# A change to a kernel

A Trainium2 kernel in raw Bass. Each change is traced through the code before it is run; then its result is given, and at the end why.

## The inputs

From the reference program:

~~~python
D_MODEL = 1024
BATCH = 1
SEQ = 256
DEPTH = 2
MEM_LEN = 256
HEAD_DIM = 64
EPS = 1e-6
A_WIDTH = D_MODEL // 2
A_HEADS = A_WIDTH // HEAD_DIM
MOBA_BLOCK = 256
MOBA_TOPK = 3
MOBA_QCHUNK = 64
B_HEADS = 4
B_VW = D_MODEL // 4
B_DV = B_VW // B_HEADS
B_DK = B_DV // 2
B_KW = B_HEADS * B_DK
GATE_RANK = 16
GATE_TEMP = 16.0
GLA_CHUNK = 64
M_WIDTH = D_MODEL // 4
M_HEADS = 4
M_DH = M_WIDTH // M_HEADS
IN_SPLITS = (A_WIDTH, A_WIDTH, A_WIDTH, A_WIDTH,
             B_KW, B_KW, B_VW, B_VW, GATE_RANK,
             M_WIDTH, M_WIDTH)
IN_PROJ = sum(IN_SPLITS)
CHUNK = 64
N_MIXERS = 2
D_FF = 256 * ((8 * D_MODEL // 3 + 255) // 256)
RMS_EPS = 1e-6
L2_EPS = 1e-6
SC_WIDTH = 3
GDN_HEAD_DIM = 128
GDN_K_HEADS = D_MODEL // 128
GDN_V_HEADS = 2 * GDN_K_HEADS
GDN_KEY_DIM = GDN_K_HEADS * GDN_HEAD_DIM
GDN_VAL_DIM = GDN_V_HEADS * GDN_HEAD_DIM
GDN_CONV_WIDTH = 4
GDN_CONV_DIM = 2 * GDN_KEY_DIM + GDN_VAL_DIM
GDN_IN_DIM = GDN_CONV_DIM + GDN_VAL_DIM + 2 * GDN_V_HEADS
def setup_inputs(seed=0):
    out = dict(first_inputs(seed))
    for name, value in second_inputs(seed + 1).items():
        if name != "x":
            out[name + "_2"] = value
    return out
def setup_inputs(seed=0):
    import zlib
    import numpy as np
    out = dict(_drawn_inputs(seed))
    spreads = {}
    factors = {'g_q_moba': 8.0,
     'g_k_moba': 8.0,
     'b_gate_up': 2.892,
     'g_gla_out': 5.729,
     'g_mem': 8.0,
     'g_q_mem': 8.0,
     'g_k_mem': 8.0,
     'gdn_dt_bias_2': 64.0,
     'gdn_norm_w_2': 35.909,
     'gdn_a_log_2': 8.0}
    for name, (base, spread) in spreads.items():
        noise = np.random.default_rng([zlib.crc32(name.encode()), seed]).standard_normal(out[name].shape)
        drawn = base * np.exp(spread * noise) if base else spread * noise
        out[name] = __import__('jax').numpy.asarray(drawn.astype(out[name].dtype))
    for name, factor in factors.items():
        out[name] = (out[name] * factor).astype(out[name].dtype)
    return out
~~~

## The kernel

This version passes the check below. Parts that the changes do not touch are left out, as marked.

~~~python
import math
import numpy as np
import concourse.bass as bass
from concourse import mybir
from contextlib import ExitStack
F32 = mybir.dt.float32
F32R = mybir.dt.float32r
BF16 = mybir.dt.bfloat16
U8 = mybir.dt.uint8
ACT = mybir.ActivationFunctionType
ALU = mybir.AluOpType
AX = mybir.AxisListType
P = 128
T = 256
TT = T // P
D = 1024
KT = D // P
EPS = 1e-6
RING = 4
SLOT = 2048
LEAD = 2
class Chain:
    def __init__(self, eng, sem):
        self.eng, self.sem, self.n = eng, sem, 0
    def mark(self, ins):
        self.n += 1
        ins.then_inc(self.sem, 1)
# ... lines 28 to 34 left out
        self.sem, self.base = sem, base
# ... lines 36 to 41 left out
        self.w_hi = self.sb("w_hi", [P, RING, SLOT], F32R)
# ... lines 43 to 46 left out
        self.w_lo = self.sb("w_lo", [P, RING, SLOT], F32R)
        self.x = self.sb("x", [P, TT, D])
        self.x_hi = self.sb("x_hi", [P, KT, T], F32R)
        self.x_lo = self.sb("x_lo", [P, KT, T], F32R)
        self.ident = self.sb("ident", [P, P])
# ... lines 52 to 65 left out
        self.A = [self.ps(f"A{i}") for i in range(4)]
        self.G = [self.ps(f"G{i}") for i in range(2)]
        self.M = [self.ps(f"M{i}") for i in range(2)]
        self.raw_full = [self.sem(f"raw_full{i}") for i in range(RING)]
        self.w_hi_ready = self.sem("w_hi_ready")
        self.w_lo_ready = self.sem("w_lo_ready")
        self.unit_used = self.sem("unit_used")
# ... lines 73 to 82 left out
        self.sizes = []
    def columns(self, ap, width=P, side=0):
# ... lines 85 to 90 left out
    def vectors(self, name, l, width=P):
# ... lines 92 to 96 left out
    def sb(self, name, shape, dt=F32):
        t = self.ctx.enter_context(self.nc.sbuf_tensor(self.prefix + name, shape, dt))
        size = {BF16: 2, U8: 1}.get(dt, 4) * math.prod(shape[1:])
        if size % 64:
            self.ctx.enter_context(self.nc.sbuf_tensor(self.prefix + name + "_end", [P, 64 - size % 64], U8))
        return t
# ... lines 103 to 109 left out
        sem, base = self.shared[name]
# ... lines 111 to 114 left out
class Walk:
    def __init__(self, net, eng, chain_sem=None):
        self.net, self.eng, self.u = net, eng, 0
        self.chain = Chain(eng, chain_sem) if chain_sem is not None else None
    def load(self, dst_dims, src):
        u, net = self.u, self.net
        if u >= RING:
            self.eng.wait_ge(net.unit_used, u - RING + 1)
        k, m = dst_dims[0], dst_dims[-1]
        for piece in range(2):
            if len(dst_dims) == 2:
                assert k % 2 == 0
                dst = net.raw[:, u % RING, piece * k * m // 2:(piece + 1) * k * m // 2]
                dst = dst.rearrange("p (k n) -> p k n", k=k // 2)
                part = src[:, piece * k // 2:(piece + 1) * k // 2, :]
            else:
                dst = net.raw[:, u % RING, 0:k * 2 * m].rearrange("p (k g n) -> p k g n", k=k, g=2)[:, :, piece, :]
                part = src[:, :, piece, :]
            self.eng.dma_start(dst, part).then_inc(net.raw_full[u % RING], 16)
        self.u += 1
    def split_hi(self, half=None):
        net, v, act = self.net, self.u, self.eng
# ... lines 137 to 141 left out
        act.wait_ge(net.raw_full[v % RING], 32 * (v // RING + 1))
        if v >= RING:
            act.wait_ge(net.unit_used, v - RING + 1)
        ins = act.activation(net.w_hi[:, v % RING, part], net.raw[:, v % RING, part], ACT.Copy)
        if half != 0:
            ins.then_inc(net.w_hi_ready, 1)
    def split_lo(self, half=None):
        net, v, dve = self.net, self.u, self.eng
# ... lines 150 to 155 left out
        ins = dve.tensor_tensor(net.w_lo[:, v % RING, part], net.raw[:, v % RING, part],
                                net.w_hi[:, v % RING, part].bitcast(F32), ALU.subtract)
        if half != 0:
            ins.then_inc(net.w_lo_ready, 1)
    def piece(self, u, x_hi, x_lo, k0, nk, width, pieces, tt, c, ks, out, start, stop):
        net, pe = self.net, self.eng
        n = nk * pieces * width
        assert net.sizes[u] == n, (u, net.sizes[u], n)
        hi = net.w_hi[:, u % RING, 0:n].rearrange("p (k c n) -> p k c n", k=nk, c=pieces)
        lo = net.w_lo[:, u % RING, 0:n].rearrange("p (k c n) -> p k c n", k=nk, c=pieces)
# ... lines 166 to 172 left out
    def unit(self, x_hi, x_lo, k0, nk, width, banks, start, stop, pieces=1, quarter=None, ahead=0):
        net, u, pe = self.net, self.u + ahead, self.eng
        if not quarter:
            pe.wait_ge(net.w_lo_ready, u + 1)
        for tt in range(TT) if quarter is None else [quarter // 2]:
            for c in range(pieces):
                ks = range(nk) if quarter is None else range(quarter % 2 * nk // 2, (quarter % 2 + 1) * nk // 2)
# ... lines 180 to 185 stand in the diff
        net, pe = self.net, self.eng
        for tt in range(TT):
            for h in range(2):
                pe.wait_ge(*pre.lo(pre.groups.index((tt, h)) + 1))
                for q in range(2):
                    if pre.joined and (tt, h, q) in ((0, 1, 0), (0, 1, 1)):
                        pre.turn(pe, 2 + q)
                    self.unit(net.x_hi, net.x_lo, 4 * h, 4, 512, banks, h == 0, h == 1, quarter=2 * tt + q,
                              ahead=h if tt == 0 else 0)
    def last_units(self, post, parts):
        net, pe = self.net, self.eng
        u = self.u
        for tt in range(TT):
            for n, (x_hi, x_lo, k0, ready) in enumerate(parts):
                if tt == 0:
                    pe.wait_ge(net.w_lo_ready, u + n + 1)
                    if ready is not None:
                        pe.wait_ge(*ready)
                for c in range(2):
# ... lines 205 to 208 left out
                    if n == len(parts) - 1 and tt == 1 and post.then is not None:
                        if c == 1:
                            mm.then_inc(net.unit_used, 1)
                        post.then.turn(pe, c)
                if tt == 1 and (n < len(parts) - 1 or post.then is None):
                    mm.then_inc(net.unit_used, 1)
        self.u += len(parts)
class Pre:
    def __init__(self, net, name, g, before, x=None, x_hi=None, x_lo=None):
        self.net, self.g = net, g
# ... lines 219 to 226 left out
        self.hi = net.shared_sem("pre_x_hi", 4)
        self.lo = net.shared_sem("pre_x_lo", 4)
        self.r_ready = net.shared_sem("pre_r", 1)
        self.x = net.x if x is None else x
        self.x_hi = net.x_hi if x_hi is None else x_hi
        self.x_lo = net.x_lo if x_lo is None else x_lo
        self.banks = [net.G[0], net.G[1], net.M[0], net.M[1]]
    def part(self, m, n):
        tt, h = self.groups[n]
        return m[:, 4 * h:4 * h + 4, tt * P:(tt + 1) * P]
    def turn(self, pe, n):
        tt, h = self.groups[n]
# ... lines 239 to 258 left out
        tt, h = self.groups[n]
# ... lines 260 to 283 left out
        act, net = w.eng, self.net
        for tt in range(TT):
# ... lines 286 to 295 left out
        self.net, self.g_row, self.scale, self.brow_free = net, g_row, scale, brow_free
# ... lines 297 to 299 left out
        self.r_ready = net.shared_sem("post_r", 2)
# ... lines 301 to 307 left out
        act, net = w.eng, self.net
# ... lines 309 to 315 left out
        act, net = w.eng, self.net
# ... lines 317 to 338 left out
        dve, net = w.eng, self.net
# ... lines 340 to 362 left out
class Ffn:
    def __init__(self, net, name, w_gu, w_dn, pre_g, post_row, before, brow_free):
        self.net, self.w_gu, self.w_dn = net, w_gu, w_dn
# ... lines 366 to 394 left out
        for unit in self.order:
# ... lines 396 to 402 left out
    def banks(self, j):
# ... lines 404 to 409 left out
        net = self.net
# ... lines 411 to 414 left out
    def turn(self, w, j):
        net, pe = self.net, w.eng
        pe.wait_ge(*self.hidden(j + 1))
        bank = self.turn_bank(j)
# ... lines 419 to 424 left out
        net = self.net
# ... lines 426 to 428 left out
        net, pe = self.net, w.eng
# ... lines 430 to 482 left out
        net, dve = self.net, w.eng
        dve.wait_ge(net.unit_used, self.unit_end["g", j, 1])
        for tt in range(TT):
# ... lines 486 to 490 left out
        for tt in range(TT):
# ... lines 492 to 518 left out
HD = 64
HEADS_A, HEADS_M, HEADS_B = 8, 4, 4
DK_B = 32
RANK = 16
LEVELS = [64, 32, 16, 8, 4, 2, 1]
CLAMP = -43.0
CHUNKS = {"b": (2048, 512), "gb": (2560, 256), "rb": (2816, 16), "m": (2832, 512), "qa": (0, 512), "ka": (512, 512),
          "va": (1024, 512), "ga": (1536, 512)}
class Block:
    def __init__(self, net, name, l, dram, gain, before):
        self.net, self.l, self.x_before, self.name = net, l, (before[0] if l else None), name
# ... lines 530 to 535 left out
        self.before = before
# ... lines 537 to 577 left out
        self.evacs = [x[1] for x in self.steps if x[0] == "evac"]
# ... lines 579 to 585 left out
        self.evacuated = s("evacuated", 2 * len(self.evacs))
# ... lines 587 to 589 left out
        self.misc_done = s("misc_done", len(self.misc))
        self.misc_free = s("misc_free", len(self.misc))
# ... lines 592 to 606 left out
        self.u0 = len(net.sizes)
        for x in self.steps:
            if x[0] == "unit" and x[3] == "0":
                net.sizes.append(KT * CHUNKS[x[1]][1] if x[1] in ("gb", "rb") else 4 * 512)
            elif x[0] == "out" and x[3] == "0":
                net.sizes.append(4 * 512)
# ... lines 613 to 619 stand in the diff
        self.cat = net.sb("cat", [P, TT, D])
# ... lines 621 to 626 stand in the diff
        self.zb, self.soft_t = net.sb("zb", [P, T]), net.sb("soft_t", [P, T])
        self.decay = net.sb("decay", [P, T])
# ... lines 629 to 651 left out
        self.xpre = Pre(net, n, self.x_g, self.before)
        self.catT_hi = [net.x_hi, net.x_hi, self.mem_hi, self.mem_hi]
        self.catT_lo = [net.x_lo, net.x_lo, self.mem_lo, self.mem_lo]
    def misc_no(self, step):
        return self.misc.index(step)
# ... lines 657 to 660 left out
    def pool(self, pool):
        net = self.net
        if self.x_before is not None:
            pool.wait_ge(*self.prev.misc_done(len(self.misc)))
# ... lines 665 to 669 left out
    def sp(self, w):
        def cols(m, rows, at, width):
            return m[rows[0]:rows[1], at:at + width].rearrange("(k p) n -> p k n", p=P)
        for step in self.steps:
# ... lines 674 to 680 left out
            elif step[1] in ("gb", "rb"):
                at, width = CHUNKS[step[1]]
# ... lines 683 to 685 left out
    def pe(self, w):
        net, pe = self.net, w.eng
        ident = net.ident
        def take_misc(step):
# ... lines 690 to 692 left out
            elif n >= 2:
                pe.wait_ge(*self.misc_free(n - 1))
# ... lines 695 to 706 left out
        for step in self.steps:
# ... lines 708 to 713 left out
            elif kind == "xpre":
                pe.wait_ge(*self.mempre.gained(4))
                self.xpre.pe(pe)
            elif kind == "unit":
# ... lines 718 to 724 stand in the diff
                banks = [[net.A[i % 3]], [net.A[(i + 1) % 3]]]
# ... lines 726 to 734 stand in the diff
            elif kind == "turn":
                y = step[1]
                bank = take_misc(step)
                if y == "qkb":
# ... lines 739 to 746 stand in the diff
                    first = 2 * int(y[2]) if len(y) == 3 else 0
                    parts = [src[:, :, (first + q) * P:(first + q + 1) * P] for q in range(2)]
                for q, part in enumerate(parts):
                    rows = part.shape[2]
                    for tt in range(TT):
                        mm = pe.transpose(bank[0:rows, q * T + tt * P:q * T + (tt + 1) * P],
                                          part[:, tt, :], ident[:, :])
                mm.then_inc(self.misc_done.sem, 1)
            elif kind == "z":
                bank = take_misc(step)
                pe.wait_ge(*self.misc_free(self.misc_no(("turn", "rb")) + 1))
                pe.wait_ge(*self.small_loaded(32))
                pe.matmul(bank[:, 0:T], self.w_gate[:, :], self.rbT[:, :], start=True, stop=True)\
                  .then_inc(self.misc_done.sem, 1)
            elif kind == "level":
# ... lines 762 to 779 left out
                else:
                    for t in range(TT):
                        tok = slice(t * P, (t + 1) * P)
# ... lines 783 to 798 left out
            elif kind == "score":
                n = int(step[1])
                bank = take_g(step)
                if n < HEADS_A:
                    pe.wait_ge(*self.misc_free(self.misc_no(("turn", "qa1")) + 1))
                    pe.wait_ge(*self.misc_free(self.misc_no(("turn", "ka1")) + 1))
# ... lines 805 to 826 left out
            elif kind == "pv":
                n = int(step[1])
                i = self.item_no(n)
                pe.wait_ge(*self.misc_free(self.misc_no(("pturn", step[1])) + 1))
# ... lines 831 to 836 left out
                if n < HEADS_A:
                    pe.wait_ge(*self.evacuated(2 * self.evacs.index("va") + 2))
# ... lines 839 to 849 left out
            elif kind == "cturn":
# ... lines 851 to 858 left out
                mm.then_inc(self.misc_done.sem, 1)
            elif kind == "out":
                c, h, q = (int(x) for x in step[1:4])
                if h == 1:
                    pe.wait_ge(*self.cat_lo(2))
                    if q == 0:
                        pe.wait_ge(*self.evacuated(2 * len(self.evacs)))
# ... lines 866 to 873 left out
    def act(self, w):
        net, act = self.net, w.eng
        for step in self.steps:
# ... lines 877 to 881 left out
            elif kind == "rms":
                self.mempre.act_r(w, self.r_mem)
                self.xpre.act_r(w)
            elif kind == "hi":
                w.split_hi(int(step[1]))
            elif kind == "evac":
                c = step[1]
                i = 2 * self.evacs.index(c)
# ... lines 890 to 897 stand in the diff
                    act.activation(self.y[c][:, tt, :], net.A[(i + tt) % 3][:, 0:width], ACT.Copy,
                                   scale=r[:, tt:tt + 1]).then_inc(self.evacuated.sem, 1)
            elif kind == "norm1":
# ... lines 901 to 903 left out
                w.chain(act.activation(self.ssh[:, i, 0:n], self.ssh[:, i, 0:n], ACT.Ln,
                                       scale=1.0 / HD, bias=EPS))
# ... lines 906 to 911 stand in the diff
                if kind == "cturn":
                    g = int(step[1])
                    act.activation(self.catT_hi[g][:, 2 * g:2 * g + 2, :], bank[:, :], ACT.Copy)\
                       .then_inc(self.misc_free.sem, 1)
                    continue
                if kind == "pturn":
                    n = int(step[1])
                    width = (3 if n < HEADS_A else 4) * P
                    ins = act.activation(self.PT[:, self.item_no(n) % 2, 0:width], bank[:, 0:width], ACT.Copy)
                elif kind == "z":
                    ins = act.activation(self.zb[:, :], bank[:, 0:T], ACT.Identity, bias=self.b_gate)
# ... lines 923 to 930 stand in the diff
                    first = 2 * int(y[2]) if len(y) == 3 else 0
                    ins = act.activation(dst[:, first:first + 2, :], bank[:, :], ACT.Copy,
                                         scale=self.head_g[y[0:2]])
                ins.then_inc(self.misc_free.sem, 1)
            elif kind == "decay":
                act.wait_ge(*self.misc_free(self.misc_no(("z",)) + 1))
# ... lines 937 to 944 left out
            elif kind == "gate1":
# ... lines 946 to 949 left out
                if step[1] != "a":
                    w.chain.sync()
                    w.chain(act.activation(g, g, ACT.Ln, bias=1.0))
                    act.activation(g, g, ACT.Exp, scale=-1.0).then_inc(self.sigm.sem, 1)
            elif kind in ("gate_ln", "gate_exp"):
# ... lines 955 to 958 left out
                else:
                    act.activation(g, g, ACT.Exp, scale=-1.0).then_inc(self.sigm.sem, 1)
# ... lines 961 to 978 left out
        for step in self.steps:
# ... lines 980 to 983 left out
    def dve(self, w):
        net, dve = self.net, w.eng
        w.chain.mark(dve.memset(self.ones[:, :], 1.0))
        w.chain(dve.memset(self.att[:, :, :, :], 0.0))
        for step in self.steps:
# ... lines 989 to 995 left out
            elif kind == "norm1":
# ... lines 997 to 1000 left out
                if y != "gla":
                    c = {"mk": "mem", "qm": "m"}.get(y, y)
                    dve.wait_ge(*self.evacuated(2 * self.evacs.index(c) + 2))
# ... lines 1004 to 1010 left out
            elif kind == "norm2":
# ... lines 1012 to 1015 left out
                for tt in range(TT):
                    s = src[:, tt, :].rearrange("p (h d) -> p h d", d=HD)
                    r = self.ssh[:, i, tt * heads:(tt + 1) * heads].unsqueeze(2).to_broadcast([P, heads, HD])
                    ins = dve.tensor_tensor(s, s, r, ALU.mult)
# ... lines 1020 to 1025 stand in the diff
                w.chain(dve.scalar_tensor_tensor(out=self.soft_t[:, :], in0=self.zb[:, :], scalar=0.0,
                                                 in1=self.soft_t[:, :], op0=ALU.min, op1=ALU.subtract))
                w.chain(dve.tensor_tensor_scan(self.decay[:, :], self.ones[:, :], self.soft_t[:, :], 0.0,
                                               ALU.mult, ALU.add))
# ... lines 1030 to 1037 left out
            elif kind == "spread":
                dve.wait_ge(*self.b_exp(1))
                dve.wait_ge(*self.misc_free(self.misc_no(("turn", "qkb")) + 1))
# ... lines 1041 to 1046 left out
            elif kind == "gate1":
                y, g = self.gate_src[step[1]]
                c = {"b": "gb", "m": "m", "a": "ga"}[step[1]]
                dve.wait_ge(*self.evacuated(2 * self.evacs.index(c) + 2))
# ... lines 1051 to 1151 left out
class Conv:
    def __init__(self, net, name, dram, gain, before, brow_free):
        self.net = net
# ... lines 1155 to 1161 left out
        self.width = taps.shape[0]
# ... lines 1163 to 1191 left out
    def banks(self, n):
        A = self.net.A
        return (A[0], A[1]) if n % 2 == 0 else (A[2], A[3])
    def pe(self, w):
        net, pe = self.net, w.eng
        if not self.pre.joined:
            self.pre.pe(pe)
        for step in self.steps:
# ... lines 1200 to 1213 left out
            elif kind in ("turncv", "turnb"):
                half = int(step[1])
                src, banks, sem, ready = (self.cvs, net.G, self.cv_turned, self.cv) if kind == "turncv" \
# ... lines 1217 to 1236 left out
    def act(self, w):
        net, act = self.net, w.eng
        if not self.pre.joined:
            self.pre.act(w)
        for step in self.steps:
# ... lines 1242 to 1259 left out
            elif kind == "turncv":
                half = int(step[1])
                for pair in range(2):
# ... lines 1263 to 1265 left out
                    for kk in range(2):
                        k = 4 * half + 2 * pair + kk
                        at = (self.width - 1) * KT + k
                        ins = act.activation(self.t[:, 2 * pair + kk, :],
                                             net.G[pair][:, kk * T:(kk + 1) * T], ACT.Copy,
                                             scale=self.taps[:, at:at + 1])
# ... lines 1272 to 1284 left out
        net, dve = self.net, w.eng
        if not self.pre.joined:
            self.pre.dve(w)
        for step in self.steps:
# ... lines 1289 to 1336 left out
NQ = 4
class Gdn:
    def __init__(self, net, name, dram, gain, before, brow_free):
        self.net, self.name = net, name
# ... lines 1341 to 1347 left out
        self.width, self.ctiles = taps.shape[0], taps.shape[1] // P
# ... lines 1349 to 1351 left out
        self.evacuated = s("evacuated")
        self.ba = {x: s(f"ba_{x}") for x in ("act", "dve", "pe")}
        self.a3_pe = s("a3_written")
        self.a3_act = s("a3_read_act")
# ... lines 1356 to 1375 left out
        self.o_sq, self.o_r, self.o_ready = s("o_sq"), s("o_r"), s("o_ready")
# ... lines 1377 to 1380 left out
        for c in self.chunks:
            net.sizes += [KT * 32] if c == "ba" else [4 * 512] * 2
        net.sizes += [4 * 512] * 8
        self.post.end = len(net.sizes)
        self.steps = [tuple(x.split(":")) for x in self.schedule()]
        self.evacs = [x[1] for x in self.steps if x[0] == "evac"]
        self.silus = [x[1] for x in self.steps if x[0] == "silu" and x[2] == "0"]
# ... lines 1388 to 1394 stand in the diff
        z = [c for c in self.chunks if c[0] == "z"]
        def add_core(i):
# ... lines 1397 to 1403 left out
        def quarter(unit, extras):
            steps.append(unit)
            if extras and extras[0].startswith("evac"):
                steps.append(extras.pop(0))
            core()
# ... lines 1409 to 1415 stand in the diff
        turned_at = {(10, 2): ["ot:0"], (10, 4): ["ot:1"], (11, 1): ["ot:2"], (11, 2): ["ot:3"]}
        for n, c in enumerate(conv + z):
            if n == 0:
                continue
            slots = [[] for _ in range(2 * NQ)]
# ... lines 1421 to 1427 stand in the diff
                    slots[1], slots[2] = [f"vt:{two}:0"], [f"vt:{two}:1"]
                else:
                    slots[1:4] = [f"l2:{two}"], [f"norm:{two}:0"], [f"norm:{two}:1"]
# ... lines 1431 to 1464 left out
    def u_of(self, c):
        return self.u[:, [x for x in self.evacs if x != "ba"].index(c) % 2]
    def tensors(self, net):
# ... lines 1468 to 1471 left out
        self.yba = net.sb("gd_ba", [P, TT, 32])
# ... lines 1473 to 1480 left out
        self.before = net.sb("gd_before", [P, P])
# ... lines 1482 to 1486 left out
            o_hi, o_lo = (net.sb(f"gd_o_{n}", [P, GV // 2, T], F32R) for n in ("hi", "lo"))
# ... lines 1488 to 1491 left out
        self.QK = [self.QK_all[g // 4][:, 4 * (g % 4):4 * (g % 4) + 4, :] for g in range(GH)]
        self.MT = [self.MT_all[g // 4][:, 4 * (g % 4):4 * (g % 4) + 4, :] for g in range(GH)]
# ... lines 1494 to 1499 stand in the diff
        self.vn = self.X
        self.S = self.MT
        self.qs = self.Tm
    def pool(self, pool):
        net = self.net
        self.post.pool(pool)
        for dst, src in zip((self.a_row, self.dt_row, self.n_row), self.rows_dram):
# ... lines 1507 to 1516 left out
        def masked(m, g, lev):
            return pool.tensor_tensor(m, self.MT[g], net.level_f[:, lev, :].unsqueeze(1).to_broadcast([P, 4, P]),
                                      ALU.mult).then_inc(self.c_pool[g % 2].sem, 1)
        def solve(half):
            D, inv = self.D, self.D_inv
# ... lines 1522 to 1535 left out
        for step in self.steps:
# ... lines 1537 to 1554 left out
        sem, per = {"pe": (self.c_pe, 12), "act": (self.c_act, 8), "dve": (self.c_dve, 6),
                    "pool": (self.c_pool, 4)}[engine]
# ... lines 1557 to 1570 left out
    def a3_take(self, eng, step):
        n = self.a3.index(step)
        if n:
            kinds = [x[0] if x[0] == "ot" else "dve" if x[0] in ("conv", "qk") else "act" for x in self.a3[:n]]
            sem = {"dve": self.a3_dve, "act": self.a3_act, "ot": self.o_lo_ready}[kinds[-1]]
            eng.wait_ge(*sem(kinds.count(kinds[-1])))
        return self.net.A[3]
    def a3_ready(self, eng, step):
        eng.wait_ge(*self.a3_pe(self.a3.index(step) + 1))
    def pe(self, w):
        net, pe = self.net, w.eng
        ident = net.ident
        if not self.pre.joined:
            self.pre.pe(pe)
        for step in self.steps:
            kind = step[0]
            if kind == "first":
                w.first_units(self.pre, [[net.A[0]], [net.A[1]]])
            elif kind == "unit":
# ... lines 1590 to 1604 stand in the diff
                    for t in range(TT):
                        mm = pe.matmul(bank[:, t * GV:(t + 1) * GV], self.tri[:, :], self.g[:, t, :],
                                       start=True, stop=True)
                    mm.then_inc(self.a3_pe.sem, 1)
                elif step[1] == "2":
                    bank = self.a3_take(pe, step)
                    pe.matmul(bank[:, T:T + GV], ident[:, P - 1:P].to_broadcast([P, P]), self.G[:, 0, :],
                              start=True, stop=True).then_inc(self.a3_pe.sem, 1)
            elif kind == "conv":
                c, part = step[1], int(step[2])
                bank = self.a3_take(pe, step)
                pe.wait_ge(*self.evacuated(2 * self.evacs.index(c) + 2))
# ... lines 1617 to 1622 left out
                mm.then_inc(self.a3_pe.sem, 1)
            elif kind == "norm":
# ... lines 1625 to 1627 left out
                pe.matmul(bank[:, :], self.ones[:, :],
                          self.sg[:, 2 * part:2 * part + 2, :].rearrange("p k t -> p (k t)"),
                          start=True, stop=True).then_inc(self.a3_pe.sem, 1)
            elif kind == "kk":
# ... lines 1632 to 1634 left out
                pe.wait_ge(*self.ba["act"](2))
# ... lines 1636 to 1646 left out
            elif kind == "qk":
# ... lines 1648 to 1656 left out
                mm.then_inc(self.a3_pe.sem, 1)
            elif kind == "vt":
# ... lines 1659 to 1663 left out
                mm.then_inc(self.a3_pe.sem, 1)
# ... lines 1665 to 1695 left out
    def core_pe(self, pe, g, x):
        net = self.net
# ... lines 1698 to 1732 left out
        elif x == "p0":
            pe.wait_ge(*dve(3))
            pe.wait_ge(*self.a3_act(self.vt_read(g)))
# ... lines 1736 to 1764 left out
        step = ("vt", f"v{g // 2}", "1")
        n = self.a3.index(step)
        return len([x for x in self.a3[:n + 1] if x[0] not in ("conv", "qk", "ot")])
    def act(self, w):
        net, act = self.net, w.eng
        if not self.pre.joined:
            self.pre.act(w)
        for step in self.steps:
            kind = step[0]
            if kind == "first":
                w.split_hi()
                self.pre.act_r(w)
                act.wait_ge(*self.pre.r_ready(1))
                w.split_hi()
            elif kind in ("unit", "out"):
                if int(step[-1]) < 2:
                    w.split_hi(int(step[-1]))
            elif kind == "evac":
                c = step[1]
# ... lines 1784 to 1800 stand in the diff
                    w.chain(act.activation(self.beta[:, :, :], self.beta[:, :, :], ACT.Ln, bias=1.0))
                    w.chain(act.activation(self.beta[:, :, :], self.beta[:, :, :], ACT.Exp, scale=-1.0))
                    w.chain(act.activation(self.tb[:, :, :], self.g[:, :, :], ACT.Abs))
                    w.chain(act.activation(self.tb[:, :, :], self.tb[:, :, :], ACT.Exp, scale=-1.0))
                    w.chain.mark(act.activation(self.tb[:, :, :], self.tb[:, :, :], ACT.Ln, bias=1.0))
                    act.activation(self.a_row[:, :], self.a_row[:, :], ACT.Exp).then_inc(sem.sem, 1)
                elif step[1] == "1":
# ... lines 1808 to 1814 stand in the diff
                    self.a3_ready(act, step)
                    act.activation(self.tail[:, :], net.A[3][:, T:T + GV], ACT.Copy).then_inc(self.a3_act.sem, 1)
                elif step[1] == "3":
                    act.wait_ge(*self.ba["dve"](3))
                    act.activation(self.tail[:, :], self.tail[:, :], ACT.Exp).then_inc(sem.sem, 1)
            elif kind == "conv":
# ... lines 1821 to 1823 left out
                if n and part == 0:
                    before = self.silus[n - 1]
                    if before[0] == "v":
                        act.wait_ge(*self.a3_act(self.act_reads(("vt", before, "1"))))
# ... lines 1828 to 1846 left out
            elif kind == "norm":
                self.a3_ready(act, step)
                half = self.sg[:, 2 * int(step[2]):2 * int(step[2]) + 2, :].rearrange("p k t -> p (k t)")
                act.activation(half, net.A[3][:, :], ACT.Ln, bias=EPS).then_inc(self.a3_act.sem, 1)
                act.wait_ge(*self.a3_act(self.act_reads(step)))
                act.activation(half, half, ACT.Exp, scale=-0.5).then_inc(self.rsq.sem, 1)
# ... lines 1853 to 1916 left out
    def act_reads(self, step):
        n = self.a3.index(step)
        return len([x for x in self.a3[:n + 1] if x[0] not in ("conv", "qk", "ot")])
    def ctile(self, c):
        return {"q": 0, "k": GH, "v": 2 * GH}[c[0]] + 4 * int(c[1])
    def core_act(self, w, g, x):
        net, act = self.net, w.eng
# ... lines 1924 to 1935 left out
        elif x == "p0":
            act.wait_ge(*pe(8))
            w.chain.mark(act.activation(self.kn[:, i, :], bg[:, tile(2)], ACT.Copy))
            for j in range(2):
                h = 2 * g + j
                ins = act.activation(self.vn[i][:, j, :], bg[:, tile(j)], ACT.Copy,
                                     scale=self.beta[:, 0, h:h + 1])
# ... lines 1943 to 1946 left out
        elif x == "p2":
            act.wait_ge(*pe(10))
            act.wait_ge(*dve(5))
            for j in range(2):
                h = 2 * g + j
                ins = act.activation(self.qs[i][:, j, :], bg[:, tile(2 + j)], ACT.Copy,
                                     scale=self.eG[:, 1, h:h + 1])
        elif x == "p3":
            act.wait_ge(*pe(11))
            for j in range(2):
                h = 2 * g + j
                ins = act.activation(self.vn[i][:, 2 + j, :], bm[:, tile(j)], ACT.Copy,
                                     scale=self.beta[:, 1, h:h + 1])
# ... lines 1960 to 1962 left out
    def dve(self, w):
        net, dve = self.net, w.eng
        if not self.pre.joined:
            self.pre.dve(w)
        for step in self.steps:
# ... lines 1968 to 1971 left out
            elif kind in ("unit", "out"):
                if int(step[-1]) >= 2:
                    w.split_lo(int(step[-1]) - 2)
# ... lines 1975 to 1981 stand in the diff
                                      self.dt_row[:, :].unsqueeze(1).to_broadcast([P, TT, GV]), ALU.add)\
                       .then_inc(sem.sem, 1)
                    dve.wait_ge(*self.ba["act"](1))
# ... lines 1985 to 1992 left out
                elif step[1] == "2":
                    dve.wait_ge(*self.a3_act(self.act_reads(step)))
# ... lines 1995 to 2026 left out
            elif kind == "norm":
# ... lines 2028 to 2031 left out
                dst = (self.qT if c[0] == "q" else self.kT)[:, first:first + 2, :].rearrange("p k t -> p (k t)")
                dve.scalar_tensor_tensor(out=dst, in0=self.t[:, half, :].rearrange("p k t -> p (k t)"),
                                         scalar=P ** -0.5 if c[0] == "q" else 1.0,
                                         in1=self.sg[:, half, :].rearrange("p k t -> p (k t)"),
                                         op0=ALU.mult, op1=ALU.mult).then_inc(self.l2.sem, 1)
# ... lines 2037 to 2121 left out
        net, dve = self.net, w.eng
# ... lines 2123 to 2125 left out
        sem = self.c_dve[i]
# ... lines 2127 to 2167 left out
def program(nc, dram, out, only=None):
    with ExitStack() as ctx:
        net = Net(nc, ctx, dram)
        x_in, out_t = dram["x"][0].rearrange("(t p) d -> p t d", p=P), out[0].rearrange("(t p) d -> p t d", p=P)
        phases, before, brow_free = [], (net.x_in, 16, "columns"), None
# ... lines 2173 to 2310 left out
~~~

## The check

Each version is built for the chip and then run in the instruction-level simulator with its race detector on. The run must end, and the outputs must be finite and agree with the reference within bounds. A version can fail by a data race, a semaphore race, a deadlock, NaN or inf, wrong values, a read of memory that it has not written, or a refusal by the build. The simulator fills memory that was never written with NaN and refuses most reads of bytes that still belong to an earlier tile.

## Change 1, to the kernel above

~~~diff
--- before.py
+++ after.py
@@ -180,6 +180,22 @@
                 mm = self.piece(u, x_hi, x_lo, k0, nk, width, pieces, tt, c, ks, banks[tt][c][:, 0:width],
                                 start, stop)
         if quarter in (None, 3):
+            mm.then_inc(net.unit_used, 1)
+            self.u += 1
+    def turned_unit(self, x_hi, x_lo, nk, width, bank, quarter):
+        net, u, pe = self.net, self.u, self.eng
+        n = nk * width
+        assert net.sizes[u] == n, (u, net.sizes[u], n)
+        hi = net.w_hi[:, u % RING, 0:n].rearrange("p (k n) -> p k n", k=nk)
+        lo = net.w_lo[:, u % RING, 0:n].rearrange("p (k n) -> p k n", k=nk)
+        if quarter == 0:
+            pe.wait_ge(net.w_lo_ready, u + 1)
+        out = bank[0:width, 0:T]
+        for k in range(quarter * nk // 4, (quarter + 1) * nk // 4):
+            pe.matmul(out, hi[:, k, :], x_hi[:, k, :], start=k == 0, stop=False)
+            pe.matmul(out, lo[:, k, :], x_hi[:, k, :], start=False, stop=False)
+            mm = pe.matmul(out, hi[:, k, :], x_lo[:, k, :], start=False, stop=k == nk - 1)
+        if quarter == 3:
             mm.then_inc(net.unit_used, 1)
             self.u += 1
     def first_units(self, pre, banks):
@@ -613,7 +629,7 @@
         self.u_out = len(net.sizes) - 4
     def tensors(self, net):
         self.y = {c: net.sb(f"y_{c}", [P, TT, w]) for c, w in
-                  (("mem", 512), ("b", 512), ("gb", 256), ("rb", 16), ("m", 512), ("qa", 512),
+                  (("mem", 512), ("b", 512), ("gb", 256), ("m", 512), ("qa", 512),
                    ("ka", 512), ("va", 512))}
         self.y["ga"] = self.y["qa"]
         self.gate = net.sb("gate", [P, TT, D])
@@ -621,6 +637,7 @@
         self.qaT, self.kaT = net.sb("qaT", [P, 4, T]), net.sb("kaT", [P, 4, T])
         self.qmT, self.kmT = net.sb("qmT", [P, 2, T]), net.sb("kmT", [P, 2, T])
         self.qbT, self.kbT = net.sb("qbT", [P, T]), net.sb("kbT", [P, T])
+        self.y_rb = net.sb("y_rb", [RANK, T])
         self.rbT = net.sb("rbT", [RANK, T])
         self.w_gate = net.sb("w_gate", [RANK, P])
         self.g_gla = net.sb("g_gla", [P, HD])
@@ -718,7 +735,7 @@
                 c, h, q = step[1], int(step[2]), int(step[3])
                 i = 2 * self.evacs.index(c)
                 if h == 0 and q % 2 == 0:
-                    if i + q // 2 > 2:
+                    if i + q // 2 > 2 and (c != "rb" or q == 0):
                         pe.wait_ge(*self.evacuated(i + q // 2 - 2))
                     elif i + q == 0 and self.x_before is not None:
                         pe.wait_ge(*self.x_before(1))
@@ -726,9 +743,11 @@
                 if c == "mem":
                     pe.wait_ge(*self.mempre.lo(self.mempre.groups.index((q // 2, h)) + 1))
                     w.unit(self.mem_hi, self.mem_lo, 4 * h, 4, 512, banks, h == 0, h == 1, quarter=q)
-                elif c in ("gb", "rb"):
-                    if c == "rb" and q == 0:
+                elif c == "rb":
+                    if q == 0:
                         pe.wait_ge(*self.xpre.lo(4))
+                    w.turned_unit(net.x_hi, net.x_lo, KT, RANK, banks[0][0], q)
+                elif c == "gb":
                     w.unit(net.x_hi, net.x_lo, 0, KT, CHUNKS[c][1], banks, True, True, quarter=q)
                 else:
                     w.unit(net.x_hi, net.x_lo, 4 * h, 4, 512, banks, h == 0, h == 1, quarter=q)
@@ -739,8 +758,8 @@
                     pe.wait_ge(*self.evacuated(2 * self.evacs.index("b") + 2))
                     parts = [self.y["b"][:, :, 0:P], self.y["b"][:, :, P:2 * P]]
                 elif y == "rb":
-                    pe.wait_ge(*self.evacuated(2 * self.evacs.index("rb") + 2))
-                    parts = [self.y["rb"][:, :, :]]
+                    pe.wait_ge(*self.xpre.r_ready(1))
+                    parts = [net.r[:, :].unsqueeze(2).to_broadcast([P, TT, RANK])]
                 else:
                     src = self.src[y[0:2]][0]
                     pe.wait_ge(*self.normed(self.norms.index(y[0:2]) + 1))
@@ -890,8 +909,10 @@
                 act.wait_ge(net.unit_used, self.unit_end(c))
                 if c == "mem":
                     act.wait_ge(*self.xpre.r_ready(1))
-                elif c == "rb":
-                    act.wait_ge(*self.xpre.r_ready(1))
+                if c == "rb":
+                    act.activation(self.y_rb[:, :], net.A[i % 3][0:RANK, 0:T], ACT.Copy)\
+                       .then_inc(self.evacuated.sem, 2)
+                    continue
                 width = self.y[c].shape[2]
                 r = self.r_mem if c == "mem" else net.r
                 for tt in range(TT):
@@ -906,6 +927,8 @@
                 act.activation(self.ssh[:, i, 0:n], self.ssh[:, i, 0:n], ACT.Exp, scale=-0.5)\
                    .then_inc(self.rhead.sem, 1)
             elif kind in ("turn", "z", "pturn", "cturn"):
+                if step == ("turn", "rb"):
+                    continue
                 m = self.misc_no(step)
                 bank = net.M[m % 2]
                 act.wait_ge(*self.misc_done(m + 1))
@@ -923,8 +946,6 @@
                 elif step[1] == "qkb":
                     w.chain.mark(act.activation(self.qbT[:, :], bank[:, 0:T], ACT.Copy, scale=DK_B ** -0.5))
                     ins = act.activation(self.kbT[:, :], bank[:, T:2 * T], ACT.Copy)
-                elif step[1] == "rb":
-                    ins = act.activation(self.rbT[:, :], bank[0:RANK, 0:T], ACT.Copy)
                 else:
                     y = step[1]
                     dst = {"qa": self.qaT, "ka": self.kaT, "qm": self.qmT, "mk": self.kmT}[y[0:2]]
@@ -1020,6 +1041,12 @@
                     if tt == 0:
                         w.chain.mark(ins)
                 ins.then_inc(self.normed.sem, 1)
+            elif step == ("turn", "rb"):
+                m = self.misc_no(step)
+                dve.wait_ge(*self.evacuated(2 * self.evacs.index("rb") + 2))
+                dve.wait_ge(*self.misc_done(m + 1))
+                dve.tensor_tensor(self.rbT[:, :], self.y_rb[:, :], net.M[m % 2][0:RANK, 0:T], ALU.mult)\
+                   .then_inc(self.misc_free.sem, 1)
             elif kind == "decay":
                 dve.wait_ge(net.consts, net.masks_at)
                 dve.wait_ge(*self.soft(1))
@@ -1388,7 +1415,7 @@
         self.norms = [x for x in self.steps if x[0] == "norm"]
         self.l2s = [x[1] for x in self.steps if x[0] == "l2"]
         self.a3 = [x for x in self.steps if x[0] in ("conv", "norm", "vt", "ba", "qk", "ot")]
-        self.a3 = [x for x in self.a3 if (x[0] != "ba" or x[1] in "12") and (x[0] != "ot" or int(x[1]) < 4)]
+        self.a3 = [x for x in self.a3 if (x[0] != "ba" or x[1] in "t12") and (x[0] != "ot" or int(x[1]) < 4)]
     def schedule(self):
         steps, cores = [], [[], []]
         conv = [c for c in self.chunks if c[0] in "qkv"]
@@ -1409,7 +1436,7 @@
             steps.extend(extras)
         steps += ["first:k0", "evac:k0"]
         for q in range(NQ):
-            quarter(f"unit:ba:0:{q}", ["evac:ba", "ba:0"] if q == 3 else [])
+            quarter(f"unit:ba:0:{q}", ["evac:ba"] if q == 3 else [])
         blocks = {(3, 0): ["blocks:0"], (3, 3): ["gather:0"], (4, 2): ["solved:0"], (4, 5): ["spread:0"],
                   (4, 1): ["blocks:1"], (4, 4): ["gather:1"], (5, 3): ["solved:1"], (5, 6): ["spread:1"]}
         core_at = {(5, 2): 0, (6, 7): 1, (8, 4): 2, (9, 7): 3}
@@ -1421,7 +1448,7 @@
             one = conv[n - 1] if 1 <= n <= len(conv) else None
             two = conv[n - 2] if 2 <= n <= len(conv) + 1 else None
             if n == 1:
-                slots[3], slots[7] = ["ba:1"], ["ba:2", "ba:3"]
+                slots[0], slots[3], slots[7] = ["ba:t", "ba:0"], ["ba:1"], ["ba:2", "ba:3"]
             if two:
                 slots[0] = [f"silu:{two}:2"]
                 if two[0] == "v":
@@ -1494,6 +1521,7 @@
         self.ML, self.Tm, self.U, self.X = (
             [net.sb(f"gd_{n}{i}", [P, 4, P]) for i in range(2)] for n in ("ML", "T", "U", "X"))
         self.D, self.D_inv = net.sb("gd_D", [P, 16, 16]), net.sb("gd_Dinv", [P, 16, 16])
+        self.baT = self.D[0:32, :, :].rearrange("p r c -> p (r c)")
         self.D_part = net.sb("gd_Dpart", [P, 64])
         self.o_hi, self.o_lo = [o_hi, net.x_hi], [o_lo, net.x_lo]
         self.ot_banks = [net.A[3]] * 4 + [net.G[0], net.M[0], net.G[1], net.M[1]]
@@ -1590,15 +1618,22 @@
                 c, h, q = step[1], int(step[2]), int(step[3])
                 n = self.evacs.index(c)
                 i = 2 * n
-                if q % 2 == 0 and h == 0 and i + q // 2 > 2:
+                if q % 2 == 0 and h == 0 and i + q // 2 > 2 and (c, q) != ("ba", 2):
                     pe.wait_ge(*self.evacuated(i + q // 2 - 2))
                 banks = [[net.A[i % 3]], [net.A[(i + 1) % 3]]]
                 if c == "ba":
-                    w.unit(net.x_hi, net.x_lo, 0, KT, 32, banks, True, True, quarter=q)
+                    w.turned_unit(net.x_hi, net.x_lo, KT, 32, banks[0][0], q)
                 else:
                     w.unit(net.x_hi, net.x_lo, 4 * h, 4, 512, banks, h == 0, h == 1, quarter=q)
             elif kind == "ba":
-                if step[1] == "1":
+                if step[1] == "t":
+                    bank = self.a3_take(pe, step)
+                    pe.wait_ge(*self.evacuated(4))
+                    for t in range(TT):
+                        mm = pe.transpose(bank[:, t * 32:(t + 1) * 32], self.baT[:, t * P:(t + 1) * P],
+                                          ident[0:32, 0:32])
+                    mm.then_inc(self.a3_pe.sem, 1)
+                elif step[1] == "1":
                     bank = self.a3_take(pe, step)
                     pe.wait_ge(*self.ba["dve"](2))
                     pe.wait_ge(*self.masks(1))
@@ -1784,17 +1819,26 @@
                 n = self.evacs.index(c)
                 act.wait_ge(net.unit_used, self.u0 + (2 * n + 1 if n else 2))
                 if c == "ba":
-                    dst = self.yba
-                else:
-                    dst = self.u_of(c)
-                    if c[0] == "z" and int(c[1]) >= 2:
-                        act.wait_ge(*self.o_ready(int(c[1]) - 1))
+                    act.activation(self.baT, net.A[2 * n % 3][0:32, 0:T], ACT.Copy)\
+                       .then_inc(self.evacuated.sem, 2)
+                    continue
+                dst = self.u_of(c)
+                if c[0] == "z" and int(c[1]) >= 2:
+                    act.wait_ge(*self.o_ready(int(c[1]) - 1))
                 for tt in range(TT):
                     act.activation(dst[:, tt, :], net.A[(2 * n + tt) % 3][:, 0:dst.shape[2]], ACT.Copy,
                                    scale=net.r[:, tt:tt + 1]).then_inc(self.evacuated.sem, 1)
             elif kind == "ba":
                 sem = self.ba["act"]
-                if step[1] == "0":
+                if step[1] == "t":
+                    self.a3_ready(act, step)
+                    for t in range(TT):
+                        ins = act.activation(self.yba[:, t, :], net.A[3][:, t * 32:(t + 1) * 32], ACT.Copy,
+                                             scale=net.r[:, t:t + 1])
+                        if t == 0:
+                            w.chain.mark(ins)
+                    ins.then_inc(self.a3_act.sem, 1)
+                elif step[1] == "0":
                     act.wait_ge(*self.ba["dve"](1))
                     act.wait_ge(*self.small_loaded(48))
                     w.chain(act.activation(self.beta[:, :, :], self.beta[:, :, :], ACT.Exp, scale=-1.0))
@@ -1808,7 +1852,7 @@
                     self.a3_ready(act, step)
                     act.activation(self.G[:, :, :], net.A[3][:, 0:TT * GV].rearrange("p (t h) -> p t h", t=TT),
                                    ACT.Copy).then_inc(self.a3_act.sem, 1)
-                    act.wait_ge(*self.a3_act(1))
+                    act.wait_ge(*self.a3_act(self.act_reads(step)))
                     w.chain(act.activation(self.eG[:, :, :], self.G[:, :, :], ACT.Exp))
                     act.activation(self.neG[:, :, :], self.eG[:, :, :], ACT.Copy, scale=-1.0).then_inc(sem.sem, 1)
                 elif step[1] == "2":
@@ -1975,7 +2019,7 @@
             elif kind == "ba":
                 sem = self.ba["dve"]
                 if step[1] == "0":
-                    dve.wait_ge(*self.evacuated(4))
+                    dve.wait_ge(*self.a3_act(1))
                     dve.wait_ge(*self.small_loaded(48))
                     w.chain.mark(dve.tensor_scalar(self.beta[:, :, :], self.yba[:, :, 0:GV], CLAMP, None, ALU.max))
                     dve.tensor_tensor(self.g[:, :, :], self.yba[:, :, GV:2 * GV],
~~~

### Trace

1. Hunks in order.
 - `turned_unit`: weights stationary, x moving, out `bank[0:width, 0:T]`, `unit_used` +1 at quarter 3.
 - `y["rb"]` is dropped and `y_rb` [16, T] added.
 - Block PE unit: the `evacuated` wait for rb at q=2 is dropped; rb uses `banks[0][0]`.
 - `turn rb`: transposes a broadcast of `net.r` and waits on `xpre.r_ready(1)`.
 - ACT evac rb: one copy into `y_rb`, `evacuated` +2, no `r_ready` wait.
 - ACT skips `turn rb`; DVE multiplies into `rbT` and increments `misc_free`.
 - Gdn: `ba:t` joins `a3`, `ba:0` moves, `baT` is a view of `D`.
 - Gdn PE, ACT and DVE branches and `a3_act` counts follow.

2. `turned_unit`, ba: nk=8, width=32, n=256, and `net.sizes` holds `KT * 32` = 256. For rb n=128 = 8*16. Quarters cover k 0-1, 2-3, 4-5, 6-7. `start=k == 0` stands only on the first hi product, and stop on the last lo product at k=7. Stationary is [128,32] or [128,16], moving is [128,256], and output is [32,256] or [16,256] fp32, 1 KiB of a bank. The three products hi·hi, lo·hi and hi·lo match the split idea. No other group opens in that bank meanwhile. Legal and right.

3. Banks in Gdn. k0 has n=0 and banks A[0], A[1]; ba has i=2, so `banks[0][0]` is A[2] and ACT reads `net.A[2 * n % 3]` = A[2]. ba q=0 has 2>2 false, and A[2] has no earlier user in this phase. q=2 would have needed A[0], which is no longer written, so the dropped wait guards nothing. Next chunk i=4: q=0 takes A[1], waits `evacuated(2)`, k0 read out. q=2 takes A[2], waits `evacuated(3)`; the count goes 2 to 4 in one step, only after ba's copy. i=6: A[0], waits 4. Closed.

4. Same arithmetic in Block: rb at i waits `evacuated(i-2)`, which frees A[i%3] from item i-3. The next chunk waits i, then i+1; the second is met by the +2. Its bank is A[(i+3)%3] = A[i%3]. ACT alone increments `evacuated` in the printed lines. Is an increment of 2 on a compute instruction legal? The Trainium skill lists compute semaphores as stepping by 1 beside DMA's 16. It gives no refusal for a compute instruction with 2, and says for DMA that larger amounts are written. This stays a small risk.

5. Does dropping `r_ready` before evac rb expose `net.r`? The rb copy has no scale. Later chunks use `scale=r[...]` on ACT, which wrote r. Evac mem still waits `xpre.r_ready(1)`. Step order is left out, but mem is pipelined on `mempre.lo` groups and PE's `xpre` step waits on `mempre.gained(4)`, pointing to mem first. With mem first the wait is already taken on ACT. PE takes its own `xpre.r_ready(1)`.

6. `turn rb`: part is [P, TT, 16] with step 0; rows=16; transposes fill `bank[0:16, 0:128]` and `[0:16, 128:256]`. Each row then holds r by token, matching the columns of `y_rb`. DVE's `tensor_tensor` has one SBUF and one PSUM input, both starting at partition 0, and writes SBUF; the skill's PSUM page allows one PSUM tensor input. It waits `evacuated(2*idx+2)` for `y_rb` and `misc_done(m+1)` for the bank. Product (w·x)·r equals the old value. z waits `misc_free(rb+1)` before reading `rbT`.

7. Can `misc_free` be met by the wrong increment, now that ACT and DVE both add to it? Let rb be item m. If z is item m+1, PE passes `misc_free(m+1)` only when all m+1 earlier frees are in, and ACT cannot free z sooner. So nothing after rb gets ahead. If another turn stood between rb and z, ACT could free it first and z could read `rbT` unwritten. If a turn stood just before rb and after evac rb on ACT, DVE could free rb first and z's `take_misc` wait on m would be ambiguous. If that turn stood before evac rb, DVE's `evacuated` wait orders it. The step list and `take_misc` head are left out. rb is the first x chunk (`xpre.lo(4)` is waited there alone); qkb needs all of chunk b, so rb and z adjacent at the front is the natural reading. mk is the one other candidate: its turn needs norm1, Ln, Exp and norm2 first. This does not close, nor does it lead to a failure.

8. `baT` = `D[0:32]` as [32, 256]. ACT writes it at evac ba and PE waits `evacuated(4)` = 2 (k0) + 2 (ba). Input [32,128] with `ident[0:32, 0:32]` gives [128,32] at columns 0:32 and 32:64 of A[3]. Who writes D afterwards? The solve starts at `blocks` in chunk 3, fed by PE's kk products, which wait on `ba["act"](2)` and sit behind these transposes on PE, whose matmuls complete in program order by the skill's TensorE page. Whether some early fill of D exists is left out.

9. A[3]: `ba:t` is placed in slot 0 of n=1, where `two` is None, so it heads `a3` unless the left-out slot lines put a conv before it. `a3_take` then skips its wait, as n=0. Was A[3] still busy from the former phase? x of this phase has been consumed by the pre, k0 and ba were computed, and `evacuated(4)` was waited; the earlier phase's read-outs lie behind x.

10. Counts on `a3_act`: before, ba:1 was the first ACT read (`a3_act(1)`). Now ba:t is read 1 and ba:1 is read 2, given by `self.act_reads(step)`. DVE ba:0 waits `a3_act(1)`, which rides on the t=1 copy; t=0 is chain-marked, and ACT is strict FIFO. ba:2 and norm use `act_reads`; `vt_read` counts by the list too. `kinds` maps ba to "act". ba:t precedes ba:0, ba:1 and ba:2 in every engine's step order, so no cycle arises. On PE and ACT the printed branches test step[1] explicitly, so t matches only its own; the middle of DVE's chain is left out.

11. Deadlock in Block: DVE at `turn rb` waits for evac rb and PE's turn, both earlier or equal in the shared step list. PE's `r_ready` comes from the `rms` step. No cycle. Space grows by 1024 - 128 = 896 bytes per partition, small.

12. Weighing: arithmetic, bank rotation and the changed counts hold. The riskiest access is PE's z read of `rbT` behind the `misc_free` now shared by two engines; `misc_free(self.misc_no(("turn", "rb")) + 1)` closes it when rb and z are adjacent. The leading failure, were it otherwise, is a semaphore race there. The printed lines establish no fault, so a pass is the forecast, with moderate confidence.

Verdict before the run: it passes the check (chance of passing: 64 in 100).

### Result

The version passed the check. It also gave the right result on a Trainium2 chip.

## Why change 1 passed

A near version failed with a data race:

~~~text
PsumBankConflict: PSUM bank conflict (core 0): PE WRITE(A2) and the earlier Activation READ(A2) both use PSUM bank 2, partitions 0-31, and nothing orders them: the earlier instruction is Activation instruction #50 and engine PE is only synchronized with Activation instructions through #49.
Prior Instruction I-1140 : ACT Activation out=[dt.float32@block0_y_rb_set+128:[[256, 16], [1, 128]]] in=[dt.float32@A2_set+128:[[512, 16], [1, 128]], 0, 1, 0] func=ActivationFunctionType.Copy  update:S[block_evacuated]++1
[cut]
~~~

From that version to this one:

~~~diff
--- before.py
+++ after.py
@@ -911,8 +911,6 @@
                     act.wait_ge(*self.xpre.r_ready(1))
                 if c == "rb":
-                    for tt in range(TT):
-                        tok = slice(tt * P, (tt + 1) * P)
-                        act.activation(self.y_rb[:, tok], net.A[i % 3][0:RANK, tok], ACT.Copy)\
-                           .then_inc(self.evacuated.sem, 1)
+                    act.activation(self.y_rb[:, :], net.A[i % 3][0:RANK, 0:T], ACT.Copy)\
+                       .then_inc(self.evacuated.sem, 2)
                     continue
                 width = self.y[c].shape[2]
@@ -1822,8 +1820,6 @@
                 act.wait_ge(net.unit_used, self.u0 + (2 * n + 1 if n else 2))
                 if c == "ba":
-                    for tt in range(TT):
-                        tok = slice(tt * P, (tt + 1) * P)
-                        act.activation(self.baT[:, tok], net.A[2 * n % 3][0:32, tok], ACT.Copy)\
-                           .then_inc(self.evacuated.sem, 1)
+                    act.activation(self.baT, net.A[2 * n % 3][0:32, 0:T], ACT.Copy)\
+                       .then_inc(self.evacuated.sem, 2)
                     continue
                 dst = self.u_of(c)
~~~

The change folds two banks into one. Before it, rb and ba were read out as two copies, `net.A[(i + tt) % 3]`, one bank each, so each +1 on `evacuated` freed its own bank. With `turned_unit` both token halves lie in `banks[0][0]`, that is A[i%3]. The next chunk's start is i+2. Its q=0 waits `evacuated(i)`, and its q=2 waits `evacuated(i + q // 2 - 2)`, which is rb's i+1, and then writes A[(i+3)%3] = A[i%3].

One copy with `.then_inc(self.evacuated.sem, 2)` takes the count from i to i+2 only when the whole bank has been read, so i+1 cannot be seen early.

The near version used two copies with +1 each. The first brought the count to i+1 and released PE while the second still read the bank. The message names that second copy: it reads from element 128 of A2, is Activation #50, and PE is synchronized only through #49. The rule, that a wait value must cover the last reader of the bank, comes from the code's counts. The PSUM page adds that two engines on one bank and quadrant at the same time raise a hardware error. The ba lines have the same form. In Gdn the next chunk waits 3 for A[2], but before that PE has already waited `evacuated(4)` at `ba:t`, which covers both ba copies.

The trace in hindsight. Steps 3 and 4 decided it: "the count goes 2 to 4 in one step" and "the second is met by the +2". That is what the near version lacked.

Step 4 is likely wrong on one point: "rb at i waits `evacuated(i-2)`". The message puts rb in A2, and step 7 makes it the first x chunk, so likely i = 2. Then `i + q // 2 > 2` is false at q=0 and there is no wait; A2 has no earlier reader in the block.

Step 12 ranked z's `misc_free` first, though the read-out was the more fragile place. The pass settles the +2 doubt of step 4. Steps 5, 7, 8 and 9 rested partly on left-out lines (step list, `take_misc`, fills of D, the earlier use of A[3]).

To carry over. When a change moves two separately counted PSUM read-outs into one bank, recompute which count the next writer of that bank waits for, and check that no partial read-out can reach it.
